# A change to a kernel

A Trainium2 kernel in raw Bass. Each change is traced through the code before it is run; then its result is given, and at the end why.

## The inputs

From the reference program:

~~~python
D_MODEL = 1024
BATCH = 1
SEQ = 512
DEPTH = 2
D_CONV = D_MODEL
CONV_WIDTH = 3
RET_HEADS = 4
RET_QK_DIM = 128
RET_V_DIM = 256
RET_QK = RET_HEADS * RET_QK_DIM
RET_V = RET_HEADS * RET_V_DIM
CHUNK = 128
ROPE_BASE = 10000.0
D_FF = 4 * D_MODEL
EPS = 1e-6
MAX_START = 1024
IN_SIZES = (D_CONV, D_CONV, D_CONV, RET_QK, RET_QK, RET_V, RET_V, D_MODEL, D_MODEL)
D_IN = 3 * D_CONV + 2 * RET_QK + 2 * RET_V + 2 * D_MODEL
DEPTH_2 = 1
GRID_W = 64
CTX_LEN = 256
N_MIXERS = 2
N_MOD = 6
NORM_EPS = 1e-6
NA_HEADS = 16
NA_HEAD_DIM = D_MODEL // NA_HEADS
NA_WIN_H = 8
NA_WIN_W = 16
HY_FILTER_WIDTH = 64
HY_EMB_DIM = 33
HY_BANDS = (HY_EMB_DIM - 1) // 2
HY_SHORT_WIDTH = 3
HY_DECAY_TARGET = 1e-2
HY_SHORT_DECAY_PCT = 0.3
HY_LONG_DECAY_PCT = 1.5
D_FF_2 = 2816
FFN_CONV_WIDTH = 3
_drawn_inputs = setup_inputs
def setup_inputs(seed=0):
    out = dict(first_inputs(seed))
    for name, value in second_inputs(seed + 1).items():
        if name != "x":
            out[name + "_2"] = value
    return out
def setup_inputs(seed=0):
    import zlib
    import numpy as np
    out = dict(_drawn_inputs(seed))
    spreads = {}
    factors = {'ret_norm': 6.576,
     'norm_final': 2.727,
     'l0_norm1_2': 7.842,
     'l0_na_q_gain_2': 8.0,
     'l0_na_k_gain_2': 8.0,
     'l0_na_rpb_2': 8.0,
     'l0_ffn_conv_b_2': 31.567,
     'l0_norm2_2': 8.0}
    for name, (base, spread) in spreads.items():
        noise = np.random.default_rng([zlib.crc32(name.encode()), seed]).standard_normal(out[name].shape)
        drawn = base * np.exp(spread * noise) if base else spread * noise
        out[name] = __import__('jax').numpy.asarray(drawn.astype(out[name].dtype))
    for name, factor in factors.items():
        out[name] = (out[name] * factor).astype(out[name].dtype)
    return out
~~~

## The kernel

This version passes the check below. Parts that the changes do not touch are left out, as marked.

~~~python
from contextlib import ExitStack
import numpy as np
import concourse.bass as bass
from concourse import mybir
F32 = mybir.dt.float32
F32R = mybir.dt.float32r
I32 = mybir.dt.int32
ACT = mybir.ActivationFunctionType
ALU = mybir.AluOpType
AX_X = mybir.AxisListType.X
P = 128
D = 1024
DT = D // P
S = 512
DEPTH = 2
EPS = 1e-6
RING = 4
BLK = DT * P
LOW_COLS = 2 * P
RH, RQK, RV = 4, 128, 256
TOK = S // P
ROPE_BASE = 10000.0
FF = 4 * D
FF_GROUPS = FF // D
# ... lines 25 to 42 left out
LAYER_JOBS = JOB_FF + FF_GROUPS * FF_GROUP_JOBS
# ... lines 44 to 51 left out
LAYER_TILES = TILE_FF + FF_GROUPS * DT
# ... lines 53 to 56 left out
MOD_TILES = 6 * DT
MOD_LAYER = MOD_TILES // DEPTH
MOD_GROUP = MOD_LAYER // FF_GROUPS
MOD_CTX = 2 * DT // FF_GROUPS
MOD_REST = MOD_GROUP - MOD_CTX
MOD_ORDER = [t for g in range(FF_GROUPS) for t in
             [g * MOD_CTX + s for s in range(MOD_CTX)] + [2 * DT + g * MOD_REST + s for s in range(MOD_REST)]]
MOD_ORDER += range(2 * DT + FF_GROUPS * MOD_REST, MOD_TILES)
CTX = 256
GRID_W, GRID_H = 64, S // 64
NH, HD = 16, 64
WIN = 16
CT = CTX // P
TILES = NH // 2
STEPS = TOK
KEYS = 256
# ... lines 73 to 75 left out
REAL_KEYS = [s.stop - s.start for s in REAL]
MASKS = sum(REAL_KEYS)
MASK_OFF = [0, REAL_KEYS[0], REAL_KEYS[0] + REAL_KEYS[1]]
UNIT_KEYS = KEYS + CTX
HEAD_KEYS = S + CTX
# ... lines 81 to 85 left out
V_STARTS = [0, 64, 192, 320, 384]
# ... lines 87 to 95 left out
ATT_JOB = DEPTH * LAYER_JOBS
ATT_ROUND = ATT_JOB // RING
ATT_JOBS = 3 * TILES
WO_JOB = ATT_JOB + ATT_JOBS
# ... lines 100 to 102 left out
ATT_TILE = DEPTH * LAYER_TILES
ATT_EV = DEPTH * EV_LAYER
# ... lines 105 to 110 left out
PAR_FINAL = DEPTH * PAR_LAYER
# ... lines 112 to 117 left out
PAR_BMOD = PAR_CB2 + FF2_T
PAR_BCTX = PAR_BMOD + 2 * MOD_TILES
PAR_FREQ = PAR_BCTX + 4 * DT
PAR_COND = PAR_FREQ + 1
PARAMS = -(-(PAR_COND + 2 * DT) // 8) * 8
HALF_PI = float(np.pi / 2)
PI_LOW = 3.1415925
INV_2PI = float(1.0 / (2.0 * np.pi))
TWO_PI_1 = 6.28125
TWO_PI_2 = 1.9350051879882812e-03
TWO_PI_3 = float(2 * np.pi - 6.28125 - 1.9350051879882812e-03)
ROUND_MAGIC = 12582912.0
# ... lines 130 to 136 stand in the diff
        KB = 1024
        base = -(-nc.sbuf_base // 64) * 64
        def at(name, offset, shape, dt=F32):
            return nc.alloc_sbuf_tensor_at(name, [P, *shape], dt, offset=base + offset)
        def pair(name, offset):
            return (at(name + "_hi", offset, [DT, S], F32R), at(name + "_lo", offset + 16 * KB, [DT, S], F32R),
                    at(name + "_hi_f", offset, [DT, S]), at(name + "_lo_f", offset + 16 * KB, [DT, S]))
        X = at("X", 0, [DT, S])
        H_hi, H_lo, Hf, Hlf = pair("H", 16 * KB)
        A_hi, A_lo, Af, Alf = pair("A", 48 * KB)
        B_hi, B_lo, Bf, Blf = pair("B", 80 * KB)
        C_hi, C_lo, Cf, Clf = pair("C", 112 * KB)
# ... lines 149 to 153 left out
        par = at("par", 204 * KB, [PARAMS])
        ones = at("ones", 204 * KB + 4 * PARAMS, [P])
        mod = at("mod", 204 * KB + 4 * PARAMS + 512, [2 * MOD_TILES])
# ... lines 157 to 159 left out
        mod_ctx = at("mod_ctx", 204 * KB + 4 * PARAMS + 512 + 8 * MOD_TILES + 320, [4 * DT])
        rstd = at("rstd", 207 * KB, [S])
        rstd_sq = at("rstd_sq", 209 * KB, [S])
        token_rstd = at("token_rstd", 211 * KB, [2 * TOK])
# ... lines 164 to 170 left out
        ctx_acc = at("ctx_acc", 106 * KB, [MOD_CTX, P])
        mod_w = at("mod_w", 80 * KB, [MOD_GROUP, BLK])
        ST = at("ST", 112 * KB, [3, 2, S], F32R)
        st_tmp = at("st_tmp", 124 * KB, [2, S])
        V_hi = at("V_hi", 80 * KB, [TOK, RH * RV], F32R)
        V_lo = at("V_lo", 96 * KB, [TOK, RH * RV], F32R)
# ... lines 177 to 183 left out
        weigh_roots = at("weigh_roots", 211 * KB + 128, [DT])
        eps_sq = at("eps_sq", 211 * KB + 192, [1])
        SUM1, SQUARES1 = 2, (0, 1)
        q_hi = at("q_hi", 96 * KB, [2, S], F32R)
        q_lo = at("q_lo", 100 * KB, [2, S], F32R)
        q_lo_f = at("q_lo_f", 100 * KB, [2, S])
        k_hi = at("k_hi", 104 * KB, [2 * HEAD_KEYS + S - CTX], F32R)
        k_lo = at("k_lo", 110 * KB, [2 * HEAD_KEYS + S - CTX], F32R)
        k_lo_f = at("k_lo_f", 110 * KB, [2 * HEAD_KEYS + S - CTX])
        v_sb = at("v_sb", 116 * KB, [2, 7, P])
        prob = at("prob", 123 * KB, [2, S])
        pt = at("pt", 127 * KB, [2, 4, 2, P])
# ... lines 196 to 202 stand in the diff
        vt = at("vt", 94 * KB, [S])
        bias = at("bias", 192 * KB, [BIAS_SLOTS * BIAS_LEN + CTX])
        vt_ctx = at("vt_ctx", 203 * KB, [CTX])
        ctx_sq = at("ctx_sq", 72 * KB, [DT, CTX])
        ctx_sum = at("ctx_sum", 218 * KB, [CTX])
        ctx_root = at("ctx_root", 219 * KB, [CTX])
        gated = at("gated", 112 * KB, [2, S + 2])
        conv = at("conv", 120 * KB, [2, S])
        gains = at("gains", 204 * KB + 4 * PARAMS + 512 + 8 * MOD_TILES + 128, [3 * DT + 8])
        stat = at("stat", 204 * KB + 4 * PARAMS + 512 + 8 * MOD_TILES + 256, [12])
        MIN, SUM, INV, IDLE = 0, 2, 4, 6
# ... lines 214 to 219 stand in the diff
        w_hi_ready = sem("w_hi_ready")
        w_lo_ready = sem("w_lo_ready")
        jobs_done = sem("jobs_done")
        bank_free = sem("bank_free")
        tiles_ready = sem("tiles_ready")
        ev_ready = sem("ev_ready")
        ss_ready = sem("ss_ready")
        ms_ready = sem("ms_ready")
        rt_ready = sem("rt_ready")
        h_scaled = sem("h_scaled")
        h_high = sem("h_high")
        sc_ready = sem("sc_ready")
# ... lines 232 to 239 left out
        mod_read = sem("mod_read")
# ... lines 241 to 243 left out
        u_ready = sem("u_ready")
        ss1_ready = sem("ss1_ready")
        last_squared = sem("last_squared")
        ms1_ready = sem("ms1_ready")
        rt1_ready = sem("rt1_ready")
        ctx_loaded = sem("ctx_loaded")
        ctx_squared = sem("ctx_squared")
        par_loaded = sem("par_loaded")
        decay_loaded = sem("decay_loaded")
        angles_ready = sem("angles_ready")
        sines_ready = sem("sines_ready")
        cond_sig = sem("cond_sig")
# ... lines 256 to 261 stand in the diff
        ctx_ms_ready = sem("ctx_ms_ready")
        ctx_rt_ready = sem("ctx_rt_ready")
        hc_scaled = sem("hc_scaled")
        hc_high = sem("hc_high")
        hc_ready = sem("hc_ready")
        ctx_mm = sem("ctx_mm")
        sq_ready = {kind: sem(f"sq_{kind}_ready") for kind in ("kc", "k", "q")}
        raw_copied = {kind: sem(f"raw_{kind}_copied") for kind in ("kc", "k", "q")}
        sum_ready = {kind: sem(f"sum_{kind}_ready") for kind in ("kc", "k", "q")}
        root_ready = {kind: sem(f"root_{kind}_ready") for kind in ("kc", "k", "q")}
        item_ready = {kind: sem(f"item_{kind}_ready") for kind in ("kc", "k", "q")}
        vt_ready = sem("vt_ready")
        v_mm = sem("v_mm")
# ... lines 275 to 287 left out
        out_stored = sem("out_stored")
        by_group = mod[:, :].rearrange("p (g s w) -> p g s w", s=MOD_GROUP, w=2)
        def vector(which, m=0, who=0):
            if who:
                return mod_ctx[:, (which * DT + m) * 2:(which * DT + m) * 2 + 1]
            at_tile = MOD_ORDER.index(which * DT + m)
            return mod[:, at_tile * 2:at_tile * 2 + 1]
        def all_of(which, who=0):
            if who:
                return mod_ctx[:, 2 * which * DT:2 * (which + 1) * DT].rearrange(
                    "p (g s w) -> p g s w", s=MOD_CTX, w=2)[:, :, :, 0]
            if which < 2:
                g = which * DT // MOD_CTX
# ... lines 301 to 306 stand in the diff
            return ap.rearrange("p (c r) -> p c r", r=GRID_H)
        def job_of(T, kind):
            return ATT_JOB + 3 * T + ("k", "q", "v").index(kind)
        def ctx_values(T):
            return ps[:, CTX_BANK, CTX:2 * CTX] if T else ps[:, OUT_BANK, 0:CTX]
        def ctx_sums(T):
            return ps[:, CTX_BANK, CTX:2 * CTX] if T else ps[:, SUM_BANK, 0:CTX]
        def head_bias(head, kind):
            o = (head % BIAS_SLOTS) * BIAS_LEN + kind * KEYS
            own = bias[:, o:o + KEYS]
            return bass.AP(tensor=own.tensor, offset=own.offset,
                           ap=[list(own.ap[0]), [BIAS_SLOTS * BIAS_LEN - o, 2], [1, KEYS]])
        block = ctx.enter_context(nc.Block())
        @block.sync
        def _(sp):
# ... lines 322 to 325 left out
            def load_rounds(first, last):
                with sp.Fori(first, last) as i:
# ... lines 328 to 354 left out
        def _(pool):
# ... lines 356 to 363 left out
            def low_rounds(first, last):
                with pool.Fori(first, last) as i:
# ... lines 366 to 385 left out
            pool.wait_ge(late_loaded, 16 * LATE)
# ... lines 387 to 399 left out
        def _(pe):
            def product(dst, w, xs, start, stop):
                for a, (l, r) in enumerate(((0, 0), (0, 1), (1, 0))):
                    mm = nc.tensor.matmul(dst, w[l], xs[r], start=start and a == 0, stop=stop and a == 2)
                return mm
            def job(n, q, hi, lo, tiles, kt=DT):
                pe.wait_ge(w_lo_ready, n + 1)
                pe.wait_ge(bank_free, n + 1)
                for k in range(kt):
                    if tiles is not None:
                        pe.wait_ge(tiles_ready, tiles + (k + 1))
                    mm = product(ps[:, q, :], (w_hi[:, q, k * P:(k + 1) * P], w_lo[:, q, k * P:(k + 1) * P]),
                                 (hi[:, k, :], lo[:, k, :]), k == 0, k == kt - 1)
                mm.then_inc(jobs_done, 1)
            def jobs(n0, count, hi, lo, tiles, kt=DT):
                with pe.Fori(0, count // RING) as i:
                    for q in range(RING):
                        job(n0 + i * RING + q, q, hi, lo, tiles, kt)
            def norm_sum(v, by_token=False):
                pe.wait_ge(ss_ready, v + 1)
                if by_token:
                    for t in range(TOK):
                        nc.tensor.matmul(ps[:, TOKEN_BANK, 2 * t:2 * t + 2], E[:, SUMSQ, t * P:(t + 1) * P],
                                         ones[:, 0:2], start=True, stop=True)
                nc.tensor.matmul(ps[:, NORM_BANK, :], ones[:, :], E[:, SUMSQ, :], start=True,
                                 stop=True).then_inc(ms_ready, 1)
            def value_jobs(L, n0, tiles):
                pe.wait_ge(bank_free, n0 + RING)
                for i in range(V_JOBS // RING):
                    if i == 1:
                        pe.wait_ge(rt_ready, 2 * L + 1)
                        if L:
                            pe.wait_ge(mod_read, L)
                    for q in range(RING):
                        if i == 0 and q == 2:
                            norm_sum(2 * L, True)
                        pe.wait_ge(w_lo_ready, n0 + i * RING + (q + 1))
                        for kk in range(V_TILES):
                            k = q * V_TILES + kk
                            pe.wait_ge(tiles_ready, tiles + (k + 1))
                            for t in range(TOK):
                                mm = product(ps[:, i * TOK + t, :],
# ... lines 442 to 444 left out
                        mm.then_inc(jobs_done, 1)
            def attention(L, n):
                def g_job(m):
                    job(n + JOB_G + m, m % RING, H_hi, H_lo, L * LAYER_TILES + TILE_H)
                def scores(u):
                    h, j = divmod(u, TOK)
# ... lines 451 to 459 left out
                def values(u):
                    h, j = divmod(u, TOK)
# ... lines 462 to 465 left out
                    for t in range(2):
                        v = slice((2 * h + t) * P, (2 * h + t + 1) * P)
                        mm = product(ps[:, O_BANKS[h % 2] + t, j * P:S], (V_hi[:, j, v], V_lo[:, j, v]),
                                     (ST[:, u % 3, 0, 0:n], ST[:, u % 3, 1, 0:n]), j == 0, j == TOK - 1)
                    mm.then_inc(pv_done, 1)
                def variance(h):
# ... lines 472 to 474 left out
                    nc.tensor.matmul(ps[:, VAR_BANK, :], ones[:, :], Alf[:, h, :], start=True, stop=False)
                    nc.tensor.matmul(ps[:, VAR_BANK, :], ones[:, :], Alf[:, RH + h, :], start=False,
                                     stop=True).then_inc(var_ready, 1)
                units = RH * TOK
# ... lines 479 to 482 left out
                for u in range(units):
# ... lines 484 to 486 left out
                    if u % TOK == 1 and u > TOK:
                        variance(u // TOK - 1)
# ... lines 489 to 497 left out
            pe.sem_inc(mod_used, 1)
            for L in range(DEPTH):
# ... lines 500 to 518 left out
                for g in range(FF_GROUPS):
                    hi, lo = ((A_hi, A_lo), (C_hi, C_lo))[g % 2]
                    ng = n + JOB_FF + g * FF_GROUP_JOBS
                    if g == 0:
                        job(ng, 0, H_hi, H_lo, tiles + TILE_H2)
                        norm_sum(2 * L + 1)
                        for m in range(1, DT):
                            job(ng + m, m % RING, H_hi, H_lo, tiles + TILE_H2)
                    elif L == DEPTH - 1 and g == FF_GROUPS - 1:
                        for m in range(DT):
                            job(ng + m, m % RING, H_hi, H_lo, tiles + TILE_H2)
                            if m == 3:
                                pe.wait_ge(ctx_ss_ready, 1)
                                nc.tensor.matmul(ps[:, NORM_BANK, 0:CTX], ones[:, :], ctx_sum[:, :], start=True,
                                                 stop=True).then_inc(ctx_ms_ready, 1)
                    else:
# ... lines 535 to 549 stand in the diff
                return w_hi[:, q, k * P:(k + 1) * P], w_lo[:, q, k * P:(k + 1) * P]
            def dense(T, kind, first, last):
                n = job_of(T, kind)
                if first == 0:
                    pe.wait_ge(w_lo_ready, n + 1)
                    if kind == "k" and T:
                        pe.wait_ge(sq_ready["q"], T)
                    if kind == "q" and T:
                        pe.wait_ge(vt_ready, 2 * T)
                    if kind == "v":
                        pe.wait_ge(sq_ready["k"], T + 1)
                for k in range(first, last):
                    if T == 0 and kind == "k":
                        pe.wait_ge(tiles_ready, ATT_TILE + (k + 1))
                    mm = product(ps[:, n % 2, :], weight_tiles(n, k), (H_hi[:, k, :], H_lo[:, k, :]),
                                 k == 0, k == DT - 1)
                if last == DT:
                    mm.then_inc(jobs_done, 1)
            def dense_ctx(T, kind):
# ... lines 569 to 579 left out
                for k in range(DT):
                    if T == 0 and kind == "k":
                        pe.wait_ge(hc_ready, k + 1)
                    mm = product(dst, weight_tiles(n, k), (HC_hi[:, k, :], HC_lo[:, k, :]), k == 0, k == DT - 1)
                mm.then_inc(ctx_mm, 1)
            def head_sums(T, kind):
                pe.wait_ge(sq_ready[kind], T + 1)
                if kind == "kc":
                    dst, src = ctx_sums(T), sq_kc
                    pe.wait_ge(vt_ready, 2 * T)
                elif kind == "k":
                    dst, src = ps[:, SUM_BANK, :], sq_k
# ... lines 592 to 594 left out
                else:
                    dst, src = ps[:, SUM_BANK, :], sq_q
                    pe.wait_ge(root_ready["k"], T + 1)
                nc.tensor.matmul(dst, block_sb[:, :], src[:, :], start=True, stop=True).then_inc(sum_ready[kind], 1)
            def turn_values(T, part):
# ... lines 600 to 604 left out
                for c, tile in enumerate(range(4) if part == 0 else range(4, 7)):
                    if tile < len(V_STARTS):
                        src = vt[:, V_STARTS[tile]:V_STARTS[tile] + P]
                    else:
                        src = vt_ctx[:, (tile - 5) * P:(tile - 4) * P]
                    mm = nc.tensor.transpose(ps[:, SUM_BANK, c * P:(c + 1) * P], src, ident_sb[:, :])
                mm.then_inc(v_mm, 1)
            def scores(g):
# ... lines 613 to 619 left out
                first = (T % 2) * HEAD_KEYS + KEY0[i]
                for a, (l, r) in enumerate(((0, 0), (0, 1), (1, 0))):
                    for head in range(2):
                        rows = slice(HD * head, HD * head + HD)
                        mm = nc.tensor.matmul(
                            ps[:, SCORE_BANKS[head], :], (q_hi, q_lo)[l][rows, T % 2, i * P:(i + 1) * P],
                            (k_hi, k_lo)[r][rows, first:first + 2 * step].rearrange("p (a n) -> p a n", n=step)[:, :, 0:KEYS],
                            start=a == 0, stop=a == 2)
                        if a == 2:
                            mm.then_inc(s_ready, 1)
            def turn(g, head):
# ... lines 631 to 633 left out
                for c, at_col in enumerate(CHUNK_COLS[g % STEPS]):
                    mm = nc.tensor.transpose(ps[:, TURN_BANK, c * P:(c + 1) * P], prob[:, head, at_col:at_col + P],
                                             ident_sb[:, :])
                mm.then_inc(turned, 1)
            def weigh(T, side):
# ... lines 639 to 645 left out
                for c, tile in enumerate((VX0, VX1, SHARED_V[side])):
# ... lines 647 to 649 left out
                for t, (tile, rows) in enumerate(OWN_V[side]):
                    for head in range(2):
                        mm = nc.tensor.matmul(ps[cols[head], OUT_BANK, o0 + t * P:o0 + (t + 1) * P],
                                              v_sb[rows, T % 2, tile, cols[head]], pt[rows, head, 3, t, :],
                                              start=False, stop=t == 1)
                mm.then_inc(weighed, 1)
            def output(m, first, last):
                if first == 0:
# ... lines 658 to 664 left out
                for k in range(first, last):
                    pe.wait_ge(o_split, k + 1)
                    mm = product(ps[:, m, :], weight_tiles(WO_JOB + m, k), (B_hi[:, k, :], A_lo[:, k, :]),
                                 k == 0, k == DT - 1)
                if last == DT:
                    mm.then_inc(jobs_done, 1)
            def split_sum(v, last, count):
                pe.wait_ge(ss_ready, v + 1)
                nc.tensor.matmul(ps[:, NORM_BANK, :], ones[:, :], E[:, SUMSQ, :], start=True, stop=False)
                pe.wait_ge(last, count)
                nc.tensor.matmul(ps[:, NORM_BANK, :], ones[:, :], E[:, 0, :], start=False,
                                 stop=True).then_inc(ms_ready, 1)
            dense_ctx(0, "k")
# ... lines 678 to 683 stand in the diff
            dense_ctx(0, "v")
            head_sums(0, "kc")
            dense_ctx(1, "k")
            for k in range(DT):
                dense(0, "k", k, k + 1)
                dense(0, "q", k, k + 1)
            head_sums(0, "k")
            dense(0, "v", 0, DT)
            head_sums(0, "q")
            dense(1, "k", 0, DT)
            turn_values(0, 0)
            dense(1, "q", 0, 2)
# ... lines 696 to 770 left out
            for k in range(DT):
                mm = product(ps[:, 0, :], (wo_hi[:, k * P:(k + 1) * P], wo_lo[:, k * P:(k + 1) * P]),
                             (B_hi[:, k, :], A_lo[:, k, :]), k == 0, k == DT - 1)
            mm.then_inc(jobs_done, 1)
            for m in range(WO_AHEAD + 1, DT):
                job(WO_JOB + m, m % RING, B_hi, A_lo, None)
            split_sum(2 * DEPTH + 1, last_squared, 1)
            n, tile = FF2_ROUND * RING, ATT_TILE + 2 * DT
            for g, kt in enumerate(FF2_GROUPS):
                hi, lo = ((A_hi, A_lo), (B_hi, B_lo))[g % 2]
                if g == 0:
                    pe.wait_ge(w_lo_ready, n + 2)
                    pe.wait_ge(bank_free, n + 2)
                    for k in range(DT):
                        pe.wait_ge(tiles_ready, ATT_TILE + DT + k + 1)
                        for q in range(2):
                            mm = product(ps[:, q, :], weight_tiles(n + q, k), (H_hi[:, k, :], H_lo[:, k, :]),
                                         k == 0, k == DT - 1)
                            if k == DT - 1:
                                mm.then_inc(jobs_done, 1)
# ... lines 791 to 799 left out
        def _(act):
            act.dma_start(par[:, :], params).then_inc(par_loaded, 16)
# ... lines 802 to 822 left out
            def gate(r, s, src, dst):
                act.wait_ge(bank_free, r * RING + (s + 1 + RING))
                nc.scalar.activation(dst, src, ACT.Sigmoid).then_inc(ev_ready, 1)
# ... lines 826 to 830 left out
            def root(v, dst, by_token=False):
                act.wait_ge(ms_ready, v + 1)
                if by_token:
                    nc.scalar.activation(token_rstd[:, :], ps[:, TOKEN_BANK, 0:2 * TOK], ACT.Sqrt, bias=eps[:, :],
# ... lines 835 to 837 left out
            def stream_high(m, base, L):
                nc.scalar.activation(H_hi[:, m, :], X[:, m, :], ACT.Copy,
                                     scale=par[:, base + L * PAR_LAYER + m:base + L * PAR_LAYER + m + 1]).then_inc(h_high, 1)
# ... lines 841 to 863 left out
            def high_parts(v, shift):
                for m in range(DT):
                    act.wait_ge(h_scaled, v * DT + (m + 1))
                    nc.scalar.activation(H_hi[:, m, :], Hlf[:, m, :], ACT.Identity,
                                         bias=vector(shift, m)).then_inc(h_high, 1)
            act.wait_ge(par_loaded, 32)
            for j in range(X_PARTS):
                part = slice(j * X_PART, (j + 1) * X_PART)
                act.wait_ge(x_loaded[j], 16)
                for m in range(j * X_PART, (j + 1) * X_PART):
                    stream_high(m, PAR_NORM1, 0)
                if j < RING - 1:
                    first_high(j)
# ... lines 877 to 882 stand in the diff
                if L == 0:
                    act.wait_ge(angles_ready, 1)
                    nc.scalar.activation(rope[:, 0, :], Cf[:, 4, :], ACT.Sin).then_inc(sines_ready, 1)
                    nc.scalar.activation(rope[:, 1, :], Cf[:, 5, :], ACT.Sin).then_inc(sines_ready, 1)
                phase(r + JOB_V // RING + 1, (V_JOBS + QK_JOBS) // RING - 1)
                for m in range(EARLY_G):
                    ahead(r + JOB_G // RING, m)
                    gate(r + JOB_G // RING, m, early[:, m, :], early[:, EARLY_G + m, :])
                for h in range(RH):
                    act.wait_ge(pv_done, L * (RH * TOK) + TOK * (h + 1))
                    for t in range(2):
                        nc.scalar.activation(Clf[:, 2 * h + t, :], ps[:, O_BANKS[h % 2] + t, :], ACT.Copy)
                        sq = nc.scalar.activation(Alf[:, h + RH * t, :], ps[:, O_BANKS[h % 2] + t, :], ACT.Square)
# ... lines 896 to 908 left out
                for g in range(FF_GROUPS):
                    rg = r + (JOB_FF + g * FF_GROUP_JOBS) // RING
                    act.wait_ge(mod_used, L * FF_GROUPS + g + 1)
                    act.dma_start(mod_w[:, :, :], mod_weights[L * FF_GROUPS + g]).then_inc(mod_loaded, 16)
# ... lines 913 to 915 left out
                    elif L == DEPTH - 1 and g == FF_GROUPS - 1:
# ... lines 917 to 933 left out
                    if g < FF_GROUPS - 1:
                        phase(rg + DT // RING, DT // RING)
                    else:
                        for m in range(DT):
                            ahead(rg + (DT + m) // RING, m % RING)
                            if L < DEPTH - 1:
                                stream_parts(rg * RING + DT, m, PAR_NORM1, L + 1)
                            else:
                                if m < 6:
                                    ctx_high(2 + m)
                                final_parts(rg * RING + DT, m)
            act.wait_ge(jobs_done, ATT_JOB + RING)
# ... lines 946 to 952 stand in the diff
            def projected(T, kind):
                if kind == "kc":
                    return ps[:, CTX_BANK, 0:CTX], k_lo_f[:, (T % 2) * HEAD_KEYS + S:(T % 2 + 1) * HEAD_KEYS]
                if kind == "k":
                    return ps[:, job_of(T, kind) % 2, :], k_lo_f[:, (T % 2) * HEAD_KEYS:(T % 2) * HEAD_KEYS + S]
                return ps[:, job_of(T, kind) % 2, :], q_lo_f[:, T % 2, :]
            def squares(T, kind):
                src, raw = projected(T, kind)
                if kind == "kc":
                    act.wait_ge(ctx_mm, 2 * T + 1)
                else:
                    act.wait_ge(jobs_done, job_of(T, kind) + RING + 1)
                if T:
                    act.wait_ge(item_ready[kind], T)
                nc.scalar.activation(raw, src, ACT.Copy).then_inc(raw_copied[kind], 1)
                nc.scalar.activation(squared[kind][:, :], src, ACT.Square).then_inc(sq_ready[kind], 1)
            def head_roots(T, kind):
                act.wait_ge(sum_ready[kind], T + 1)
                src = ctx_sums(T) if kind == "kc" else ps[:, SUM_BANK, :]
                nc.scalar.activation(squared[kind][:, :], src, ACT.Sqrt, bias=eps[:, :],
# ... lines 973 to 989 left out
            act.wait_ge(ms_ready, 2 * DEPTH + 1)
# ... lines 991 to 1050 left out
            root(2 * DEPTH + 1, E[:, ROOT, :])
            high_parts(1, SH2)
            r, m0 = FF2_ROUND, 0
            for g, kt in enumerate(FF2_GROUPS):
                def gate(r, i, s):
# ... lines 1056 to 1062 left out
                    nc.scalar.activation(conv[:, t, :], conv[:, t, :], ACT.Gelu,
                                         bias=par[:, bass.ds(m + PAR_CB2, 1)]).then_inc(ev_ready, 1)
# ... lines 1065 to 1073 left out
        def _(dve):
# ... lines 1075 to 1081 left out
            def column(base, L, m=0):
                return par[:, bass.ds(L * PAR_LAYER + m + base, 1)]
            def job_done(r, q):
                dve.wait_ge(jobs_done, r * RING + (q + 1 + RING))
            def sum_squares(m):
# ... lines 1087 to 1091 left out
                return V.tensor_tensor(E[:, SUMSQ, :], E[:, SUMSQ, :], E[:, 0, :], ALU.add)
# ... lines 1093 to 1096 left out
            def stream_square(v, m):
                dve.wait_ge(sq_done, (v - 1) * DT + (m + 1))
                if m:
                    return V.tensor_tensor(E[:, SUMSQ, :], E[:, SUMSQ, :], E[:, SQUARES[m % 2], :], ALU.add)
            def add_to_stream(r, i, q):
                job_done(r, q)
                m = i * RING + q
                V.tensor_tensor(X[:, m, :], X[:, m, :], ps[:, q, :], ALU.add).then_inc(bank_free, 1)
# ... lines 1105 to 1108 left out
            def finish_last(m):
                fence()
                if m < DT - 1:
                    last = stream_square(2 * DEPTH, m)
# ... lines 1113 to 1115 left out
                if m:
                    last = V.tensor_tensor(early[:, SUM1, :], early[:, SUM1, :], early[:, SQUARES1[m % 2], :], ALU.add)
# ... lines 1118 to 1127 left out
            V.memset(ones[:, :], 1.0)
            V.memset(eps[:, :], EPS)
            V.memset(eps_sq[:, :], EPS * EPS)
            def add_square(m):
# ... lines 1132 to 1134 left out
                return V.tensor_tensor(E[:, SUMSQ, :], E[:, SUMSQ, :], Hf[:, m, :], ALU.add)
            def angles():
                V.tensor_copy(Cf[:, 0, :], z_pos[:, :])
                fence()
                V.tensor_scalar(Cf[:, 0, :], Cf[:, 0, :], par[:, PAR_FREQ:PAR_FREQ + 1], None, ALU.mult)
            def full_turns(shift):
                fence()
                V.tensor_scalar(Cf[:, 1, :], Cf[:, 0, :], INV_2PI, shift, ALU.mult, ALU.add)
                fence()
                V.tensor_scalar(Cf[:, 1, :], Cf[:, 1, :], ROUND_MAGIC, None, ALU.add)
                fence()
                V.tensor_scalar(Cf[:, 1, :], Cf[:, 1, :], -ROUND_MAGIC, None, ALU.add)
            def reduced(which):
                fence()
                V.scalar_tensor_tensor(out=Cf[:, 2, :], in0=Cf[:, 1, :], scalar=-TWO_PI_1, in1=Cf[:, 0, :],
                                       op0=ALU.mult, op1=ALU.add)
                fence()
                V.scalar_tensor_tensor(out=Cf[:, 3, :], in0=Cf[:, 1, :], scalar=-TWO_PI_2, in1=Cf[:, 2, :],
                                       op0=ALU.mult, op1=ALU.add)
                fence()
                V.scalar_tensor_tensor(out=Cf[:, 2, :], in0=Cf[:, 1, :], scalar=-TWO_PI_3, in1=Cf[:, 3, :],
                                       op0=ALU.mult, op1=ALU.add)
                fence()
                if which == 0:
                    V.tensor_scalar(Cf[:, 2, :], Cf[:, 2, :], HALF_PI, None, ALU.add)
# ... lines 1160 to 1164 left out
            pair_sum = lambda dst, a, b: V.tensor_tensor(Af[:, dst:dst + 2, :], Af[:, a:a + 2, :], Af[:, b:b + 2, :], ALU.add)
# ... lines 1166 to 1184 left out
            V.tensor_tensor(E[:, SUMSQ, :], Af[:, 0, :], Af[:, 1, :], ALU.add).then_inc(ss_ready, 1)
            def scaled_gains(which_of):
                for which, who, gain in which_of:
                    fence()
                    a = 2 if which == SC2 else who
                    V.scalar_tensor_tensor(out=gains[:, a * DT:(a + 1) * DT].rearrange("p (g s) -> p g s", s=MOD_CTX),
                                           in0=all_of(which, who), scalar=1.0,
                                           in1=par[:, gain:gain + DT].rearrange("p (g s) -> p g s", s=MOD_CTX),
                                           op0=ALU.add, op1=ALU.mult)
            for L in range(DEPTH):
                r = L * (LAYER_JOBS // RING)
                if L == 0:
                    reduced(0)
                    dve.wait_ge(cond_sig, 1)
                    V.tensor_tensor(cond[:, :, :].rearrange("p k c -> p (k c)"), cond[:, :, :].rearrange("p k c -> p (k c)"),
                                    par[:, PAR_COND:PAR_COND + 2 * DT], ALU.mult)
                invert_root(2 * L, True)
                if L == 0:
                    full_turns(0.0)
                    reduced(1)
                for i in range(V_JOBS // RING):
                    job_done(r + (JOB_V // RING + i), RING - 1)
                    for t in range(TOK):
                        bank = ps[:, i * TOK + t, :].rearrange("p (h v) -> p h v", v=RV)
                        V.tensor_reduce(small[:, 0:2], bank, AX_X, ALU.add)
# ... lines 1210 to 1212 left out
                        for h in range(2):
                            last = V.tensor_scalar(Cf[:, 0, h * RV:(h + 1) * RV], bank[:, h, :], small[:, 2 + h:3 + h],
                                                   token_rstd[:, 2 * t:2 * t + 1], ALU.add, ALU.mult)
# ... lines 1216 to 1228 left out
                for i in range(QK_JOBS // RING):
                    for q in range(RING):
# ... lines 1231 to 1238 left out
                        V.tensor_tensor(Alf[:, m, :], Cf[:, 0, :], Cf[:, 1, :], ALU.add)
# ... lines 1240 to 1242 left out
                for u in range(RH * TOK):
                    h, j = divmod(u, TOK)
                    n = S - j * P
                    dve.wait_ge(sc_ready, L * (RH * TOK) + (u + 1))
                    if u >= 3:
                        dve.wait_ge(pv_done, L * (RH * TOK) + (u - 2))
                    V.tensor_tensor(st_tmp[:, u % 2, 0:n], ps[:, RET_BANKS[u % 3], 0:n], decay_sb[:, h, 0:n], ALU.mult)
                    split(st_tmp[:, u % 2, 0:n], ST[:, u % 3, 0, 0:n], ST[:, u % 3, 1, 0:n], st_ready)
                for i in range(G_JOBS // RING):
                    for q in range(RING):
# ... lines 1253 to 1269 left out
                        if m == 0:
                            dve.wait_ge(pv_done, (L + 1) * (RH * TOK))
                        split(Clf[:, m, :], C_hi[:, m, :], C_lo[:, m, :])
                V.memset(z[:, :, 0:2], 0.0)
                with dve.Fori(0, DT // RING) as i:
                    for t in range(RING):
# ... lines 1276 to 1287 left out
                        V.scalar_tensor_tensor(out=Af[:, 5, :], in0=z[:, t % 2, 1:S + 1],
                                               scalar=column(PAR_CONV + DT, L, m), in1=Af[:, 4, :],
                                               op0=ALU.mult, op1=ALU.add)
                        fence()
                        V.scalar_tensor_tensor(out=Af[:, 4, :], in0=z[:, t % 2, 0:S],
                                               scalar=column(PAR_CONV, L, m), in1=Af[:, 5, :],
                                               op0=ALU.mult, op1=ALU.add)
# ... lines 1295 to 1308 left out
                with dve.Fori(0, PAIR_JOBS // RING) as i:
                    for q in range(0, RING, 2):
# ... lines 1311 to 1316 left out
                        V.tensor_tensor(Alf[:, m, :], Cf[:, 4, :], Alf[:, m, :], ALU.add)
# ... lines 1318 to 1330 left out
                def ctx_low(m):
                    dve.wait_ge(hc_high, m + 1)
                    V.scalar_tensor_tensor(out=HC_lo[:, m, :], in0=HC_lo_f[:, m, :], scalar=vector(SH1, m, 1),
                                           in1=HC_hi[:, m, :].bitcast(F32), op0=ALU.add,
                                           op1=ALU.subtract).then_inc(hc_ready, 1)
                def ff_up(rg, hi, lo, lo_f, context=False):
                    with dve.Fori(0, 1 if context else DT // RING) as i:
                        for s in range(DT if context else RING):
                            q, m = s % RING, i * RING + s
                            if context and s == 2:
                                dve.wait_ge(ctx_squared, 1)
                                V.tensor_reduce(ctx_sum[:, :], ctx_sq[:, :, :].rearrange("p k t -> p t k"), AX_X,
                                                ALU.add).then_inc(ctx_ss_ready, 1)
# ... lines 1344 to 1355 left out
                def mod_step(g, k):
                    if k == 0:
                        dve.wait_ge(mod_loaded, (L * FF_GROUPS + g + 1) * 16)
                    sums = [(0, MOD_GROUP, mod_w[:, :, 0:P])]
                    if L == 0:
                        sums.insert(0, (1, MOD_CTX, ctx_acc[:, :, :]))
                    for who, tiles, acc in sums:
                        if k == 0:
                            step = V.tensor_scalar(acc, mod_w[:, 0:tiles, 0:P], cond[:, 0, who:who + 1], None, ALU.mult)
                            fence()
                        else:
                            step = V.scalar_tensor_tensor(out=acc, in0=mod_w[:, 0:tiles, k * P:(k + 1) * P],
                                                          scalar=cond[:, k, who:who + 1], in1=acc,
                                                          op0=ALU.mult, op1=ALU.add)
                    return step
                def ff_down(rg, g):
                    last_group = g == FF_GROUPS - 1
                    gain = lambda m: column(PAR_NORM1 + m, L + 1)
                    for m in range(DT):
# ... lines 1375 to 1380 left out
                        elif L == DEPTH - 1:
                            if m < 6:
                                ctx_block(2 + m)
                            if m == 6:
                                ctx_low(DT - 1)
                            if m:
                                finish_last(m - 1)
                        elif m:
                            finish_stream(2 * L + 2, m - 1, gain)
                    if last_group and L == DEPTH - 1:
                        finish_last(DT - 1)
                    elif last_group:
                        finish_stream(2 * L + 2, DT - 1, gain).then_inc(ss_ready, 1)
                for g in range(FF_GROUPS):
                    rg = r + (JOB_FF + g * FF_GROUP_JOBS) // RING
# ... lines 1396 to 1408 stand in the diff
                    V.tensor_tensor(both_gains[:, DT:2 * DT], par[:, PAR_FINAL:PAR_FINAL + DT],
                                    par[:, PAR_FINAL:PAR_FINAL + DT], ALU.mult)
                    fence()
                    V.tensor_scalar(both_gains[:, DT:2 * DT], both_gains[:, DT:2 * DT], EPS, None,
                                    ALU.add).then_inc(both_ready, 1)
                else:
                    scaled_gains(((SC2, 0, PAR_N2),))
            V.tensor_scalar(gains[:, 3 * DT:3 * DT + 1], par[:, PAR_QG:PAR_QG + 1], -HD ** -0.5, None, ALU.mult)
            def adaptive(v, gain0, shift):
                dve.wait_ge(rt_ready, v + 1)
                V.reciprocal(E[:, ROOT, :], E[:, ROOT, :])
                fence()
# ... lines 1421 to 1428 left out
            def shifted_low(m, count, shift):
                dve.wait_ge(h_high, (DEPTH * 2 + (shift == SH2)) * DT + count + 1)
                V.scalar_tensor_tensor(out=H_lo[:, m, :], in0=Hlf[:, m, :], scalar=vector(shift, m),
                                       in1=H_hi[:, m, :].bitcast(F32), op0=ALU.add,
                                       op1=ALU.subtract).then_inc(tiles_ready, 1)
            def first_stream():
                dve.wait_ge(rt_ready, 2 * DEPTH + 1)
# ... lines 1436 to 1445 left out
            def final_norm(m):
# ... lines 1447 to 1450 left out
                V.scalar_tensor_tensor(out=X[:, m, :], in0=X[:, m, :], scalar=par[:, PAR_FINAL + m:PAR_FINAL + m + 1],
# ... lines 1452 to 1459 left out
            def item_parts(T, kind):
                if kind == "q":
                    return [x[:, T % 2, :] for x in (q_lo_f, q_hi, q_lo)]
                first = (T % 2) * HEAD_KEYS + (S if kind == "kc" else 0)
                return [x[:, first:first + (CTX if kind == "kc" else S)] for x in (k_lo_f, k_hi, k_lo)]
            def item_scaled(T, kind):
                root, gain = {"kc": (sq_kc, par[:, PAR_KG:PAR_KG + 1]), "k": (sq_k, par[:, PAR_KG:PAR_KG + 1]),
# ... lines 1467 to 1476 left out
            def least(g):
                T, i = divmod(g, STEPS)
                for head in range(2):
# ... lines 1480 to 1483 left out
                    V.tensor_tensor_reduce(prob[:, head, :].rearrange("p (a n) -> p a n", n=KEYS),
                                           ps[:, SCORE_BANKS[head], :].rearrange("p (a n) -> p a n", n=KEYS),
                                           head_bias(2 * T + head, KIND[i]), 1.0, BIG, ALU.add, ALU.min,
# ... lines 1487 to 1497 left out
            def values_turned(T, part):
                first, count = 4 * part, 4 - part
                dve.wait_ge(v_mm, 2 * T + part + 1)
                V.tensor_copy(v_sb[:, T % 2, first:first + count, :].rearrange("p a v -> p (a v)"),
                              ps[:, SUM_BANK, 0:count * P]).then_inc(v_ready, 1)
# ... lines 1503 to 1547 left out
            for i in range(DT // RING):
                for q in range(RING):
                    m = i * RING + q
                    job_done(WO_ROUND + i, q)
                    V.scalar_tensor_tensor(out=by_column(X[:, m, :]), in0=in_columns(ps[:, q, :]), scalar=vector(G1, m),
                                           in1=by_column(X[:, m, :]), op0=ALU.mult, op1=ALU.add).then_inc(bank_free, 1)
# ... lines 1554 to 1559 left out
            adaptive(2 * DEPTH + 1, 2 * DT, SH2)
            r, m0 = FF2_ROUND, 0
            for g, kt in enumerate(FF2_GROUPS):
                hi, lo, lo_f = ((A_hi, A_lo, Alf), (B_hi, B_lo, Blf))[g % 2]
                with dve.Fori(0, 2 * kt // RING) as i:
                    for t in range(2):
                        m = i * 2 + (m0 + t)
                        col = lambda tap: par[:, bass.ds(m + (PAR_CONV2 + tap * FF2_T), 1)]
# ... lines 1568 to 1571 left out
                        V.scalar_tensor_tensor(out=conv[:, t, :], in0=gated[:, t, 0:S], scalar=col(0), in1=conv[:, t, :],
                                               op0=ALU.mult, op1=ALU.add)
                        fence()
                        V.scalar_tensor_tensor(out=conv[:, t, :], in0=gated[:, t, 2:S + 2], scalar=col(2),
                                               in1=conv[:, t, :], op0=ALU.mult, op1=ALU.add).then_inc(conv_ready, 1)
# ... lines 1577 to 1583 left out
                for i in range(DT // RING):
                    for q in range(RING):
                        m = i * RING + q
                        job_done(r + i, q)
                        add = V.scalar_tensor_tensor(out=X[:, m, :], in0=ps[:, q, :], scalar=vector(G2, m),
                                                     in1=X[:, m, :], op0=ALU.mult, op1=ALU.add)
                        add.then_inc(bank_free, 1)
# ... lines 1591 to 1596 left out
def hybrid_stream(w_in, w_conv_out, w_ret_out, w_o, w_up, w_down):
    t = tiles_of(w_in)
    conv_b, conv_c, conv_u = t[0:DT], t[DT:2 * DT], t[2 * DT:3 * DT]
    at = 3 * DT
# ... lines 1601 to 1605 left out
    both = lambda *parts: np.stack(parts, 1).reshape(-1, P, D)
    blocks = [v, qk, g, both(conv_c, conv_u, conv_b), both(gate_b, tiles_of(w_ret_out)),
              both(gate_a, tiles_of(w_conv_out)), tiles_of(w_o)]
    for i in range(FF_GROUPS):
# ... lines 1610 to 1632 left out
def key_masks():
    masks = []
    for tile, kind in ((0, 0), (1, 1), (3, 2)):
        qc = tile * (P // GRID_H) + np.arange(P) // GRID_H
        kc = (KEY0[tile] + np.arange(KEYS)) // GRID_H
        first = np.clip(qc - WIN // 2, 0, GRID_W - WIN)[:, None]
        masks.append(np.where((kc >= first) & (kc < first + WIN), 0.0, MASKED)[:, REAL[kind]])
# ... lines 1640 to 1648 left out
def parameters(a):
    layers = [np.concatenate([columns(a["norm_mix"][l]), columns(a["norm_mlp"][l]), columns(a["ret_norm"][l]),
                              columns(a["conv_w"][l].reshape(-1))], 1) for l in range(DEPTH)]
# ... lines 1652 to 1662 left out
def kernel(**inputs):
# ... lines 1664 to 1666 left out
    blocks = [hybrid_stream(*(a[n][l] for n in ("w_in", "w_conv_out", "w_ret_out", "w_o", "w_up", "w_down")))
              for l in range(DEPTH)]
    blocks.append(attention_stream(a["l0_na_w_qkv_2"], a["l0_na_w_o_2"], a["l0_ffn_w_up_2"], a["l0_ffn_w_down_2"]))
    mod_blocks = tiles_of(a["l0_w_mod_2"])[MOD_ORDER].reshape(-1, MOD_GROUP, P, D).transpose(0, 2, 1, 3)
# ... lines 1671 to 1691 left out
~~~

## The check

Each version is built for the chip and then run in the instruction-level simulator with its race detector on. The run must end, and the outputs must be finite and agree with the reference within bounds. A version can fail by a data race, a semaphore race, a deadlock, NaN or inf, wrong values, a read of memory that it has not written, or a refusal by the build. The simulator fills memory that was never written with NaN and refuses most reads of bytes that still belong to an earlier tile.

## Change 1, to the kernel above

~~~diff
--- before.py
+++ after.py
@@ -130,7 +130,7 @@
 def build(nc, x, ctx_in, weights, mod_weights, params, positions, decay, key_mask, rpb, block_ones, ident, out):
     ROUNDS = weights.shape[0] // RING
     X_PARTS, X_PART = DT // 2, 2
-    LATE = 3
+    LATE = 2
     ctx = ExitStack()
     with ctx:
         sem = lambda name: ctx.enter_context(nc.semaphore(name))
@@ -196,7 +196,7 @@
         toeplitz = at("toeplitz", 135 * KB, [2, REACH])
         mask_sb = at("mask_sb", 137 * KB, [MASKS])
         block_sb = at("block_sb", 137 * KB + 4 * MASKS, [P])
-        ident_sb = at("ident_sb", 137 * KB + 4 * (MASKS + P), [P])
+        ident_sb = at("ident_sb", 221 * KB, [P])
         sq_q = at("sq_q", 137 * KB + 4 * (MASKS + 2 * P), [S])
         sq_kc = at("sq_kc", 139 * KB + 4 * (MASKS + 2 * P), [CTX])
         sq_k = at("sq_k", 78 * KB, [S])
@@ -214,6 +214,7 @@
         CTX_BANK, SUM_BANK, SCORE_BANKS, TURN_BANK, OUT_BANK = 2, 3, (4, 5), 6, 7
         ps = ctx.enter_context(nc.psum_tensor("ps", [P, 8, 512], F32))
         NORM_BANK, MOD_BANK, TOKEN_BANK = 4, 5, 6
+        mod_turns = ps[:, MOD_BANK:MOD_BANK + 3, :].rearrange("p b (s n) -> p (b s) n", n=P)
         RET_BANKS, VAR_BANK = (4, 5, 1), 0
         O_BANKS = (2, 6)
         w_loaded = [sem(f"w_loaded{q}") for q in range(RING)]
@@ -256,6 +257,8 @@
         mod_loaded = sem("mod_loaded")
         mod_summed = sem("mod_summed")
         mod_used = sem("mod_used")
+        mod_reduced = sem("mod_reduced")
+        ident_loaded = sem("ident_loaded")
         late_loaded = sem("late_loaded")
         toep_loaded = [sem("toep_loaded0"), sem("toep_loaded1")]
         ctx_ss_ready = sem("ctx_ss_ready")
@@ -301,6 +304,8 @@
                 return by_group[:, g:g + DT // MOD_CTX, 0:MOD_CTX, 0]
             first = MOD_ORDER.index(which * DT)
             return mod[:, 2 * first:2 * (first + DT)].rearrange("p (g s w) -> p g s w", s=MOD_CTX, w=2)[:, :, :, 0]
+        def by_tile(ap, first, count, offset=0):
+            return ap[:, offset + 2 * first:offset + 2 * (first + count)].rearrange("p (s w) -> p s w", w=2)[:, :, 0]
         def by_column(ap):
             return ap.rearrange("p (r c) -> p c r", c=GRID_W)
         def in_columns(ap):
@@ -535,15 +540,15 @@
                         jobs(ng, DT, H_hi, H_lo, tiles + TILE_H2)
                     jobs(ng + DT, DT, hi, lo, tiles + TILE_FF + g * DT)
                     pe.wait_ge(mod_summed, L * FF_GROUPS + g + 1)
-                    for s in range(MOD_GROUP):
-                        at_col = (g * MOD_GROUP + s) * 2
-                        mm = nc.tensor.matmul(ps[:, MOD_BANK, at_col:at_col + 2], mod_w[:, s, 0:P],
-                                              ones[:, 0:2], start=True, stop=True)
+                    if L == 0 and g == 0:
+                        pe.wait_ge(ident_loaded, 16)
+                    pe.wait_ge(mod_reduced, L * FF_GROUPS + g)
+                    summed = [mod_w[:, s, 0:P] for s in range(MOD_GROUP)]
                     if L == 0:
-                        for s in range(MOD_CTX):
-                            at_col = (g * MOD_CTX + s + MOD_LAYER) * 2
-                            mm = nc.tensor.matmul(ps[:, MOD_BANK, at_col:at_col + 2],
-                                                  ctx_acc[:, s, :], ones[:, 0:2], start=True, stop=True)
+                        summed += [ctx_acc[:, s, :] for s in range(MOD_CTX)]
+                    for s, src in enumerate(summed):
+                        mm = nc.tensor.transpose(ps[:, MOD_BANK + s // TOK, s % TOK * P:(s % TOK + 1) * P], src,
+                                                 ident_sb[:, :])
                     mm.then_inc(mod_used, 1)
             def weight_tiles(n, k):
                 q = n % RING
@@ -678,6 +683,7 @@
             pe.wait_ge(ctx_rt_ready, 1)
             split_sum(2 * DEPTH, sq_done, 2 * DEPTH * DT)
             pe.wait_ge(ss1_ready, 1)
+            pe.wait_ge(mod_reduced, DEPTH * FF_GROUPS)
             nc.tensor.matmul(ps[:, TOKEN_BANK, :], ones[:, :], early[:, SUM1, :], start=True,
                              stop=True).then_inc(ms1_ready, 1)
             pe.wait_ge(late_loaded, 16 * LATE)
@@ -877,6 +883,7 @@
                 nc.scalar.activation(Af[:, part, :], X[:, part, :], ACT.Square).then_inc(x_squared, 1)
             nc.scalar.activation(cond[:, :, :], par[:, PAR_COND:PAR_COND + 2 * DT], ACT.Sigmoid).then_inc(cond_sig, 1)
             act.dma_start(decay_sb[:, :, :], decay).then_inc(decay_loaded, 16)
+            act.dma_start(ident_sb[:, :], ident).then_inc(ident_loaded, 16)
             for L in range(DEPTH):
                 r = L * (LAYER_JOBS // RING)
                 norm_round(r + JOB_V // RING, 2 * L, True)
@@ -946,7 +953,6 @@
             act.wait_ge(mod_used, DEPTH * FF_GROUPS + 1)
             act.dma_start(mask_sb[:, :], key_mask).then_inc(late_loaded, 16)
             act.dma_start(block_sb[:, :], block_ones).then_inc(late_loaded, 16)
-            act.dma_start(ident_sb[:, :], ident).then_inc(late_loaded, 16)
             for side in range(2):
                 act.dma_start(toeplitz[:, side, :], rpb[side]).then_inc(toep_loaded[side], 16)
             squared = {"kc": sq_kc, "k": sq_k, "q": sq_q}
@@ -1396,13 +1402,19 @@
                     ff_up(rg, *((A_hi, A_lo, Alf) if g % 2 == 0 else (C_hi, C_lo, Clf)),
                           context=L == DEPTH - 1 and g == FF_GROUPS - 1)
                     ff_down(rg + DT // RING, g)
-                dve.wait_ge(mod_used, L * FF_GROUPS + (FF_GROUPS + 1))
-                lanes = L * (2 * MOD_LAYER)
-                V.tensor_tensor(mod[:, lanes:lanes + 2 * MOD_LAYER], ps[:, MOD_BANK, 0:2 * MOD_LAYER],
-                                par[:, lanes + PAR_BMOD:lanes + PAR_BMOD + 2 * MOD_LAYER], ALU.add)
+                    dve.wait_ge(mod_used, L * FF_GROUPS + g + 2)
+                    first = (L * FF_GROUPS + g) * MOD_GROUP
+                    reduced = V.tensor_reduce(by_tile(mod, first, MOD_GROUP), mod_turns[:, 0:MOD_GROUP, :], AX_X, ALU.add)
+                    if L == 0:
+                        reduced = V.tensor_reduce(by_tile(mod_ctx, g * MOD_CTX, MOD_CTX),
+                                                  mod_turns[:, MOD_GROUP:MOD_GROUP + MOD_CTX, :], AX_X, ALU.add)
+                    reduced.then_inc(mod_reduced, 1)
+                fence()
+                own = by_tile(mod, L * MOD_LAYER, MOD_LAYER)
+                V.tensor_tensor(own, own, by_tile(par, L * MOD_LAYER, MOD_LAYER, PAR_BMOD), ALU.add)
                 if L == 0:
-                    V.tensor_tensor(mod_ctx[:, :], ps[:, MOD_BANK, 2 * MOD_LAYER:2 * MOD_LAYER + 4 * DT],
-                                    par[:, PAR_BCTX:PAR_BCTX + 4 * DT], ALU.add).then_inc(mod_read, 1)
+                    own = by_tile(mod_ctx, 0, 2 * DT)
+                    V.tensor_tensor(own, own, by_tile(par, 0, 2 * DT, PAR_BCTX), ALU.add).then_inc(mod_read, 1)
                     scaled_gains(((SC1, 0, PAR_N1), (SC1, 1, PAR_N1)))
                     fence()
                     V.tensor_tensor(both_gains[:, 0:DT], gains[:, 0:DT], par[:, PAR_FINAL:PAR_FINAL + DT], ALU.mult)
~~~

### Trace

**Step 1. The hunks in order.**
1. `LATE = 2`: `late_loaded` is waited for at 32 instead of 48.
2. `ident_sb` moves from beside `block_sb` to 221 KB, 512 bytes per partition.
3. `mod_turns`: a view of PSUM banks 5, 6 and 7 as twelve tiles of 128 columns.
4. New semaphores `mod_reduced`, `ident_loaded`.
5. `by_tile`: every second column of `mod`, `mod_ctx` or `par`.
6. PE: two-column matmuls into bank 5 become transposes into `MOD_BANK + s // TOK`, with waits on `ident_loaded` and `mod_reduced`.
7. PE: a wait on `mod_reduced` before the `SUM1` matmul into `TOKEN_BANK`.
8. ACT: the ident DMA moves to the start, signalling `ident_loaded`.
9. ACT: the late ident DMA goes.
10. DVE: after each group, one or two `tensor_reduce` from `mod_turns` and an increment of `mod_reduced`; bias adds after the layer.

**Step 2. Sizes.** MOD_TILES = 48, MOD_LAYER = 24, MOD_GROUP = 6, MOD_CTX = 16 // 4 = 4. In layer 0 there are 10 transposes per group: s = 0..3 in bank 5, s = 4..7 in bank 6, s = 8, 9 in bank 7. In layer 1 there are 6: banks 5 and 6. The first reduce reads tiles 0..5 (bank 5 and columns 0..255 of bank 6), the second tiles 6..9. The view has twelve tiles, so the indices fit.

**Step 3. Is the arithmetic the same?** The transpose gives out[i, n] = src[n, i], and the reduce over n is the sum over partitions, which `src.T @ ones` gave. Tile s of group g lands at column 2·(g·6 + s), the column the old code used, and the odd columns were copies. The readers `vector` (`at_tile * 2`) and `all_of` (last index 0) take even columns only. The values agree.

**Step 4. Are the operands legal?** Each transpose writes 128 fp32 columns inside one bank from fp32 SBUF sources. The reduce has one PSUM input, which VectorE may read, and writes SBUF at 4-byte alignment. The bias adds use SBUF only, in place with equal patterns, after `fence()`. Nothing here is refused by the rules stated.

**Step 5. Identity.** The ACT DMA increments `ident_loaded` by 16, and PE waits for 16 before its first transpose at L = 0, g = 0. Later uses follow on the same queue. Two DMAs remain on `late_loaded`, 2·16 = 32, matching `16 * LATE`. `ctx_root` ends at 220 KB, so 221 KB is clear of the printed tensors; some allocations are left out.

**Step 6. Can the loop over groups deadlock?** `mod_used` starts at 1. After group 0 it is 2, and DVE waits for 0 + 0 + 2 = 2. PE for group 1 waits for `mod_reduced` 1, which DVE gives after group 0. For the last, L = 1, g = 3: DVE waits for 4 + 3 + 2 = 9, the ninth increment, and PE waits for `mod_reduced` 7. Before its transposes PE needs `mod_summed`, whose increment is left out; the old code waited for it at the same place. DVE now waits for the transposes before the next group's `ff_up`, and PE reaches them without anything from that next `ff_up`. No cycle shows.

**Step 7. Who else writes or reads banks 5, 6 and 7?** Until now the modulation held bank 5 alone. Bank 6 is `TOKEN_BANK`; banks 6 and 7 are the second pair of `O_BANKS`; value jobs with i = 1 write `i * TOK + t` = 4..7. Within one layer, the retention outputs are copied out by ACT into `Clf`, which DVE splits into C tiles that PE consumes before the feed-forward, so the first transposes come after those reads along that data path. The open end is the other side: what comes after the last transposes of layer 0.

**Step 8. End of layer 0 into layer 1, on PE.** At g = 3, PE issues the ten transposes with the last `mm.then_inc(mod_used, 1)`, making it 5. Next comes layer 1. `value_jobs` begins with `pe.wait_ge(bank_free, n0 + RING)`, and its i = 0 products go to banks 0..3. At i = 0, q = 2 it calls `norm_sum(2 * L, True)`, that is v = 2, by token. This waits only for `ss_ready` 3 and then runs `nc.tensor.matmul(ps[:, TOKEN_BANK, 2 * t:2 * t + 2], ...)` for t = 0..3, writing columns 0..7 of bank 6. Those columns belong to tile s = 4 of the group-3 transposes.

**Step 9. Is group 3's reduce ordered before that write?** On DVE the order is `ff_down`, ending with `finish_stream(2 * L + 2, DT - 1, gain).then_inc(ss_ready, 1)`, and only afterwards `dve.wait_ge(mod_used, ...5)` and the reduce of `mod_turns[:, 0:MOD_GROUP, :]`. So the third `ss_ready` increment is issued before the reduce. The other waits on PE's path, `bank_free`, `w_lo_ready` and `tiles_ready`, count ring banks, weights and stream tiles; the first two layers' DVE part of these comes in or before `ff_down`. Then does `mod_read` close it? `pe.wait_ge(mod_read, L)` stands under `if i == 1`, after `norm_sum` has run at i = 0. It guards the bank 4..7 value products and not the `TOKEN_BANK` matmuls. `mod_reduced` is a new name whose only PE waits are in the diff: before each group's transposes, and before the `SUM1` matmul. The former is next met at L = 1, g = 0, much later. Nothing printed orders the write after the read. PE lines 500 to 518 are left out, but the unguarded place is inside the printed `value_jobs`, and old code had no reason for a wait on bank 6 there.

**Step 10. Do the accesses really meet?** Both are released by the same moment: `ss_ready` 3 frees PE, and DVE goes straight on to its reduce, with `mod_used` 5 possibly long met. DVE streams 512 elements of bank 5 before tile 4, so PE can write bank 6 around the read, or before it. The Trainium skill's PSUM page states that a TensorE write and a VectorE read of one bank and quadrant at once is a collision error, and even the same bytes are concerned here: columns 0..7. If the write lands first, the sum for tile 4 is also wrong.

**Step 11. The other ends.** The later `SUM1` matmul into bank 6 has its wait on `mod_reduced` 8. The `i == 1` value products are covered by `mod_read`, whose increment is on a DVE instruction after the reduces and a fence. After layer 1, bank 5 to 7 use by attention follows that wait on PE. Only the layer-1 token sums are uncovered.

**Step 12. Weighing.** The forecast is failure by a data race: PE's token sums for layer 1 write bank 6 with no order against DVE's reduce of layer 0's last group. It holds on every schedule as a missing order, while wrong values would depend on timing and come after the detector's report.

Verdict before the run: it fails with a data race (chance of passing: 6 in 100).

### Result

The version failed with a data race.

~~~text
PsumBankConflict: PSUM bank conflict (core 0): PE WRITE(ps) and the earlier DVE READ(ps) both use PSUM bank 6, partitions 0-31, and nothing orders them: the earlier instruction is DVE instruction #635 and engine PE is only synchronized with DVE instructions through #633.
Prior Instruction I-13446 : DVE TensorReduce out=[dt.float32@mod_ctx_77_set+24:[[32, 128], [2, 4]]] in=[dt.float32@ps_set+3328:[[4096, 128], [128, 4], [1, 128]]] op=AluOpType.add axis=AxisListType.X  update:S[mod_reduced]++1
Current Instruction I-3566 :  PE Matmult wait:S[ss_ready]>=3 out=[dt.float32@ps_set+3072:[[4096, 128], [1, 2]]] in=[dt.float32@ones_72_set:[[128, 128], [1, 2]], dt.float32@E_85_set+1536:[[2048, 128], [1, 128]]] start_tensor_calc=True stop_tensor_calc=True tile_size=(128, 128) tile_position=(0, 0) 
~~~

## Trying a fix

Step 9 names it: the PE write at `ps_set+3072` is column 0 of bank 6, released by `ss_ready` 3. DVE #635 is the second reduce (3328, tiles 6 to 9), beyond #633. The token sums must wait for the previous layers' reduces, both included.

~~~diff
--- before.py
+++ after.py
@@ -424,4 +424,5 @@
                 pe.wait_ge(ss_ready, v + 1)
                 if by_token:
+                    pe.wait_ge(mod_reduced, v // 2 * FF_GROUPS)
                     for t in range(TOK):
                         nc.tensor.matmul(ps[:, TOKEN_BANK, 2 * t:2 * t + 2], E[:, SUMSQ, t * P:(t + 1) * P],
~~~

For v = 2 the wait is for 4, the increment on layer 0's last reduce, which covers both reduces; for v = 0 it is empty. DVE reaches that increment from `mod_used` 5, already issued by PE, so no cycle arises. The fifth increment needs `mod_used` 6, later on PE, so the count stays exact. The remaining risk is a second fault after layer 0, such as left-out tensors near 221 KB or left-out readers of `late_loaded`. Chance of passing: 85 in 100.

The patched version passed the check.

The run confirms that one wait for `mod_reduced` closes the race and brings no deadlock; the patched version was not run on a chip. The patch cures the fault: PE's write to bank 6 now follows both reduces. It gives up the overlap of those reduces with the token sums, the norm sum beside them and the value products at i = 0, q = 2 and 3, which follow on PE's queue. From i = 1 on PE already waited for `mod_read`, which comes after both reduces. The printed lines show no other place to mend.

## Why change 1 failed

The deciding rule goes by bank and quadrant, not by address, so disjoint columns do not excuse the pair. The Trainium skill's PSUM page has a TensorE write that meets a VectorE read there raise `PSUM_COLLISION` with wrong data, so a chip would be exposed when the two overlap (not run).

Before the change the modulation used bank 5 alone, which the token sums do not touch.

The trace in hindsight. The forecast was right, by the right cause; steps 8 and 9 decided it, and they hold.

Step 9 followed the first reduce, where tile 4 shares columns 0..7 with the write. The message names the second, which meets the write by bank only; the first is likely unordered too. Step 6 rested on the left-out `mod_summed` increment and step 5 on unprinted allocations. The patched version's pass, with one wait added, leaves no further fault shown there.

To carry over. When a PSUM result spreads from its own bank into banks that other phases use, check every access by another engine to each newly used bank, in the same quadrant, for an order against the new writes and reads, either by its own wait or through a chain of others. An increment issued by the reading engine before that read does not order it.
